# A change to a kernel

A Trainium2 kernel in raw Bass. Each change is traced through the code before it is run; then its result is given, and at the end why.

## The inputs

From the reference program:

~~~python
D_MODEL = 1024
BATCH = 1
SEQ = 1024
DEPTH = 2
DEC_BATCH = 8
DEC_SEQ = 4
PAST_LEN = 8192
PAGE_SIZE = 128
N_MIXERS = 2
BRANCH = D_MODEL
HEAD_DIM = 128
N_HEADS = BRANCH // HEAD_DIM
HEAD_DK = HEAD_DIM
HEAD_DV = HEAD_DIM
CONV_W = 3
HGRN_CHUNK = 64
N_CONV_LAYERS = (DEPTH + 1) // 2
N_HGRN_LAYERS = DEPTH // 2
RMS_EPS = 1e-6
LOG_F_FLOOR = -20.0
kernel_name = "hybrid_shortconv_hgrn2_decode_step"
_drawn_inputs = setup_inputs
def setup_inputs(seed: int = 0) -> dict:
    key = jax.random.key(seed)
    ks = jax.random.split(key, 11)
    E = BRANCH
    return {
        "x_prompt": jax.random.normal(ks[0], (BATCH, SEQ, D_MODEL), jnp.float32),
        "x_sample": jax.random.normal(ks[1], (DEC_BATCH, DEC_SEQ, D_MODEL), jnp.float32),
        "state_conv": jax.random.normal(ks[2], (N_CONV_LAYERS, DEC_BATCH, CONV_W - 1, E), jnp.float32),
        "state_hgrn": 0.5 * jax.random.normal(ks[3], (N_HGRN_LAYERS, DEC_BATCH, N_HEADS, HEAD_DK, HEAD_DV), jnp.float32),
        "norm_pre": 1.0 + 0.05 * jax.random.normal(ks[4], (DEPTH, D_MODEL), jnp.float32),
        "w_in": jax.random.normal(ks[5], (DEPTH, D_MODEL, 4 * E), jnp.float32) * D_MODEL ** -0.5,
        "conv_w": jax.random.normal(ks[6], (N_CONV_LAYERS, CONV_W, E), jnp.float32) * CONV_W ** -0.5,
        "hgrn_lb_logits": 0.5 * jax.random.normal(ks[7], (N_HGRN_LAYERS, E), jnp.float32),
        "hgrn_onorm": 1.0 + 0.05 * jax.random.normal(ks[8], (N_HGRN_LAYERS, HEAD_DV), jnp.float32),
        "w_out": jax.random.normal(ks[9], (DEPTH, E, D_MODEL), jnp.float32) * E ** -0.5,
        "norm_post": 1.0 + 0.05 * jax.random.normal(ks[10], (DEPTH, D_MODEL), jnp.float32),
    }
def setup_inputs(seed=0):
    import zlib
    import numpy as np
    out = dict(_drawn_inputs(seed))
    spreads = {}
    factors = {}
    for name, (base, spread) in spreads.items():
        noise = np.random.default_rng([zlib.crc32(name.encode()), seed]).standard_normal(out[name].shape)
        drawn = base * np.exp(spread * noise) if base else spread * noise
        out[name] = __import__('jax').numpy.asarray(drawn.astype(out[name].dtype))
    for name, factor in factors.items():
        out[name] = (out[name] * factor).astype(out[name].dtype)
    return out
~~~

## The kernel

This version passes the check below. Parts that the changes do not touch are left out, as marked.

~~~python
from contextlib import ExitStack
import concourse.bass as bass
from concourse import mybir
F32 = mybir.dt.float32
F32R = mybir.dt.float32r
U8 = mybir.dt.uint8
ALU = mybir.AluOpType
ACT = mybir.ActivationFunctionType
AX = mybir.AxisListType
P = 128
D = 1024
KT = D // P
NP = 1024
NB, NS = 8, 4
NSAMP = NB * NS
T = NP + NSAMP
CH = T // 3
NCH = 3
CK = NP // P
EPS = 1e-6
F_FLOOR = 2.061153622438558e-09
QSCALE = float(P) ** -0.5
B4 = 4
LEVELS = (4, 8, 16, 32, 64)
# ... lines 25 to 27 left out
HT, QT = T // 2, T // 4
# ... lines 29 to 33 left out
class Events:
    def __init__(self, sem, names):
        self.sem, self.names = sem, list(names)
        self.index = {n: k for k, n in enumerate(self.names)}
        self.cursor = 0
    def now(self, name):
        assert self.names[self.cursor % len(self.names)] == name, (name, self.names[self.cursor % len(self.names)])
        self.cursor += 1
        return self.sem
    def many(self, *names):
        for n in names:
            self.now(n)
        return self.sem, len(names)
    def at(self, round_, name):
        return round_ * len(self.names) + self.index[name] + 1
def build(nc, x_prompt, x_sample, state_conv, state_hgrn, norm_pre, w_in, conv_w, lb_logits, onorm,
          w_out, norm_post, y_prompt, y_sample, conv_p, conv_s, hgrn_p, hgrn_s):
    ctx = ExitStack()
    with ctx:
        def sb(name, shape, dt=F32):
            return ctx.enter_context(nc.sbuf_tensor(name, shape, dt))
        def sem(name):
            return ctx.enter_context(nc.semaphore(name))
# ... lines 57 to 63 left out
        arena = sb("arena", [P, ARENA])
# ... lines 65 to 158 left out
        r_am = pl.take(CK * P)
        r_kt = pl.take((CK + 1) * P)
        r_K = pl.take(T)
        r_Q, r_f, r_q, r_kr, r_vr, r_g = [pl.take(T) for _ in range(6)]
# ... lines 163 to 174 left out
        lbh = sb("lbh", [P, 2])
        r_o = r_kr
        r_sq = r_Q
# ... lines 178 to 182 left out
        o_t = rows_at(5 * D + 224 + T)
        o_g = rows_at(8 * T + 64)
        o_tr = [rows_at(8 * T + 64 + (1 + i) * D) for i in range(2)]
        assert 8 * T + 64 + 3 * D <= ARENA
        def o_part(i, half):
            rows = (wraw[:, 0].rearrange("p k c -> p (k c)"), wraw[:, 1].rearrange("p k c -> p (k c)"), r_q, r_vr)[i]
            return rows[:, half * HALF:(half + 1) * HALF]
        bank = [ctx.enter_context(nc.psum_tensor(f"bank{i}", [P, 512], F32)) for i in range(8)]
        x1_dram = nc.dram_tensor("x1_scratch", (T, D), F32, kind="Internal").ap()
        h1_dram = nc.dram_tensor("h1_scratch", (P, KT, T), F32, kind="Internal").ap()
        o_dram = nc.dram_tensor("o_scratch", (KT - 2, P, T), F32, kind="Internal").ap()
# ... lines 194 to 199 left out
        pool_ev = Events(sem("pool_ev"), ["id0", "id"] + [f"m{m}{s}" for m in MASKED for s in "abc"]
                         + [f"b{g}{s}" for g in range(3) for s in "abc"] + ["d0", "d1", "d2", "qb0"])
        S_AN = Events(sem("start_act_norm"), ["sq", "sd"])
        S_AT = Events(sem("start_act_split"), ["hi"])
        S_DN = Events(sem("start_dve_norm"), ["rs", "xn"])
        S_DT = Events(sem("start_dve_split"), ["ta", "tb"])
        S_LO = Events(sem("start_dve_lo"), ["lo"])
        T_DVE = Events(sem("sums_dve"), ["t1", "t3", "l5", "l7", "t2", "t4", "l6", "l4"])
        T_ACT = Events(sem("sums_act"), ["h5", "h7", "h6", "h4"])
        S_PE = Events(sem("start_pe"), ["ta", "tb"])
        eps_set = sem("eps_set")
        K_PE, K_DVE, K_ACT = sem("const_pe"), sem("const_dve"), sem("const_act")
        F_DVE = Events(sem("first_dve"), ["st", "cw", "a0", "a1", "a2", "last", "o"])
        W_HI = Events(sem("block_hi"), PRODUCTS)
        W_LO = Events(sem("block_lo"), ["s3", "s1", "m1", "m2", "s2", "s4", "m6", "m7", "m5", "m4", "m3"])
        M_PE = Events(sem("block_product"), [f"{m}{q}" for m in PRODUCTS for q in range(2)])
        C_ACT = Events(sem("conv_act"), [f"{s}{side}{q}" for side in "ab" for s in ("m1", "u2", "m7") for q in range(2)]
                       + ["g1", "g0"])
        PAIR = [f"c{x}{{}}{q}" for x in ("11", "22", "21") for q in range(2)]
        C_DVE = Events(sem("conv_dve"), [n.format("a") for n in PAIR] + ["u0", "u10", "u11", "st", "cw", "a0", "a1", "a2", "last"]
                       + [n.format("b") for n in PAIR[0:2]] + ["acc0"] + [n.format("b") for n in PAIR[2:]])
        O_DVE = Events(sem("conv_out_dve"), ["acc10", "acc11", "o"])
# ... lines 222 to 224 left out
        A_PO = Events(sem("out_act"), ["s0", "s1", "sd1", "sq", "sd2"])
        V_PO = Events(sem("out_dve"), ["t0", "ms", "t1", "rs", "x1", "rs2", "xn"])
        P_TR = Events(sem("turn_pe"), ["ta", "tb"])
        V_TR = Events(sem("turn_dve"), ["ga", "gb", "lo"])
        A_TR = Events(sem("turn_act"), ["hi"])
        A_P2 = Events(sem("out2_act"), ["s0", "s1", "sd1"])
        V_P2 = Events(sem("out2_dve"), ["t0", "ms", "t1", "rs", "x"])
        first_half_x = sem("first_half_x")
        V_Y = Events(sem("out2_sum"), ["y0", "y1"])
        PR = Events(sem("rec_pe"), ["vt", "dg", "L4", "kst", "L8", "os", "L16", "us", "L32", "L64",
# ... lines 235 to 241 stand in the diff
        H_ACT = Events(sem("pair_act"), [f"{w}{q}" for q in QUARTER for w in ("m1", "u2", "m7", "u4", "x")])
        H_DVE = Events(sem("pair_dve"), [f"{w}{q}" for q in QUARTER for w in ("c11", "c22", "c21")])
        H_HI = Events(sem("pair_hi"), PRODUCTS)
# ... lines 245 to 251 stand in the diff
        lb_set = sem("lb_set")
# ... lines 253 to 259 stand in the diff
        g_in = sem("norm_post_in")
        xr_in = [sem(f"residual_in{i}") for i in range(3)]
        stored = [sem(f"rows_stored{i}") for i in range(3)]
        cout = sem("conv_out")
        NW1 = 4
# ... lines 265 to 273 left out
        def wsrc(w, col):
            return w[:, bass.ds(col, P)].rearrange("(k p) c -> p k c", p=P)
        def emptied(n):
            return n + 1
        def bank_use(n):
# ... lines 279 to 285 stand in the diff
        def raw_in(p, slot):
            return 16 * p + (368, 352)[slot]
        SPLIT_OUT = {4: (1, 2), 5: (3,), 6: (4,), 7: (5,), 8: (6, 7)}
        def rows_of(i):
            return P if i < CK else NSAMP
# ... lines 291 to 293 left out
        def _(sp):
# ... lines 295 to 318 left out
            def load_pair(n, side, first=False):
                p = 2 * n + side
                for slot, t in ((0, 1 + 2 * side), (1, 2 * side)):
# ... lines 322 to 324 left out
                    else:
                        sp.wait_ge(W_LO.sem, W_LO.at(p - 1, ("m4", "m3")[slot]))
# ... lines 327 to 342 left out
            for k in range(KT):
                if k < 2:
                    sp.wait_ge(W_LO.sem, W_LO.at(LASTP, ("m4", "m3")[k]))
# ... lines 346 to 386 left out
            def load_tiles(n, side):
                p = 2 * n + side
                for slot, col in ((0, (ZC, FC + P)[side]), (1, (QC + P, VC + P)[side])):
                    src = wsrc(w_in[1], n * P + col)
                    sp.wait_ge(H_LO.sem, H_LO.at(p - 1, ("m4", "m3")[slot]))
# ... lines 392 to 396 left out
            def load_head(h):
                sp.dma_start(o_back[:, (2 * h + 1) * T:(2 * h + 2) * T], o_dram[h]).then_inc(o_in[h], 16)
            for k in range(KT):
                if k == 0:
                    sp.wait_ge(H_LO.sem, H_LO.at(LASTH, "m4"))
                    load_w(NW3, wrows(w_out[1], O_SEQ[0]), 0, None, False)
                    sp.wait_ge(H_LO.sem, H_LO.at(LASTH, "m3"))
# ... lines 404 to 490 left out
        def _(pe):
# ... lines 492 to 526 left out
            def first_group(g):
# ... lines 528 to 533 left out
                cols = slice(q % 2 * QT, (q % 2 + 1) * QT)
# ... lines 535 to 559 left out
            def pair_products(j, side, first=False):
# ... lines 561 to 589 left out
                block_product(p, "m6", X, False, lambda q: pe.wait_ge(C_ACT.sem, C_ACT.at(j - 1, f"m1{s}{q}")))
                block_product(p, "m7", Z_BANKS, True, z_free)
                block_product(p, "m5", X, False, lambda q: pe.wait_ge(C_ACT.sem, C_ACT.at(j - 1, f"u2{s}{q}")))
                if first and side == 0:
                    pe.wait_ge(T_DVE.sem, T_DVE.at(0, "l4"))
                block_product(p, "m4", Z_BANKS, False, lambda q: pe.wait_ge(C_ACT.sem, C_ACT.at(j - 1, f"m7{s}{q}")))
                block_product(p, "m3", X, False, lambda q: pe.wait_ge(C_DVE.sem, C_DVE.at(j - 1, f"c22{s}{q}")))
# ... lines 597 to 601 left out
            pe.wait_ge(C_DVE.sem, C_DVE.at(KT - 2, "last"))
# ... lines 603 to 666 left out
            def level(h, m):
# ... lines 668 to 678 left out
                mm.then_inc(PR.now(f"L{m}"), 1)
# ... lines 680 to 685 left out
            def rec(h, s, last):
# ... lines 687 to 695 left out
                    nc.tensor.transpose(bank[7][0:STK, 128:256], r_vt[:, CK * P:CK * P + STK], ident[:, :]).then_inc(PR.now("vt"), 1)
# ... lines 697 to 708 left out
                elif s == 5:
                    pe.wait_ge(VR.sem, VR.at(h, "w4"))
                    level(h, 8)
                    pe.wait_ge(AR.sem, AR.at(h, "kts"))
# ... lines 713 to 719 left out
                    mm.then_inc(PR.now("os"), 1)
                elif s == 6:
                    pe.wait_ge(VR.sem, VR.at(h, "w8"))
                    level(h, 16)
                    pe.wait_ge(AR.sem, AR.at(h, "vt"))
# ... lines 725 to 727 left out
                    mm.then_inc(PR.now("us"), 1)
                elif s == MID:
                    pe.wait_ge(VR.sem, VR.at(h, "w16"))
                    level(h, 32)
                elif s == 7:
                    pe.wait_ge(VR.sem, VR.at(h, "w32"))
                    level(h, 64)
                elif s == 8:
                    pe.wait_ge(VR.sem, VR.at(h, "w64"))
                    for c in range(CK):
                        mm = nc.tensor.transpose(bank[5 + c // 4][:, tokens(c % 4)], r_K[:, tokens(c)], ident[:, :])
                    mm.then_inc(PR.now("kt"), 1)
                elif s == 9:
                    pe.wait_ge(AR.sem, AR.at(h, "kt"))
# ... lines 742 to 744 left out
                    mm.then_inc(PR.now("u"), 1)
                elif s == 10:
                    pe.wait_ge(VR.sem, VR.at(h, f"s{CK - 1}"))
                    for c in range(CK):
                        dst = bank[3 + c // 4][:, tokens(c % 4)]
# ... lines 750 to 752 left out
                        if c % 4 == 3:
                            mm.then_inc(PR.now(f"o{c // 4}"), 1)
            def pair_quarter(j, g, last, first=False):
# ... lines 756 to 799 left out
                pe.wait_ge(H_ACT.sem, H_ACT.at(p, f"m7{q}"))
# ... lines 801 to 836 left out
            def last_z(name, q):
                cols = slice(q * QT, (q + 1) * QT)
# ... lines 839 to 855 left out
            pe.wait_ge(Z_ACT.sem, Z_ACT.at(0, "a0"))
# ... lines 857 to 862 left out
            pe.wait_ge(Z_ACT.sem, Z_ACT.at(0, "a1"))
# ... lines 864 to 895 left out
        def _(act):
            A = nc.scalar.activation
            def split_hi(s, half, used, dst=None):
                act.wait_ge(w_in_s[s], (half + LOADED) * 16)
                act.wait_ge(proj_done, used)
                A(wsplit[:, s, 0] if dst is None else dst, wraw[:, s], ACT.Copy).then_inc(w_hi, 1)
            def normalise(i):
# ... lines 903 to 909 left out
                A(small[0:r, 16 + i:17 + i], small[0:r, i:i + 1], ACT.Sqrt, bias=eps[0:r, :],
                  scale=1.0 / D).then_inc(S_AN.now("sd"), 1)
            def first_hi(t):
# ... lines 913 to 915 left out
                A(wsplit[:, t % 2, 0], wraw[:, t % 2], ACT.Copy).then_inc(w_hi, 1)
# ... lines 917 to 952 left out
            def sums_hi(name, event, dst):
# ... lines 954 to 957 left out
                A(B_OP[dst][0], h_raw[:, kk * KH:(kk + 1) * KH, tt * HT:(tt + 1) * HT],
                  ACT.Copy).then_inc(T_ACT.now(name), 1)
            def block_hi(p, name, first=False):
# ... lines 961 to 964 left out
                elif name in ("m6", "m7", "m5", "m3"):
                    act.wait_ge(W_LO.sem, W_LO.at(p, {"m6": "s2", "m7": "s3", "m5": "s1", "m3": "s4"}[name]))
# ... lines 967 to 972 left out
                A(w_block(name)[0], A_RAW[name], ACT.Copy).then_inc(W_HI.now(name), 1)
# ... lines 974 to 987 left out
            def move(j, what, s, banks, product, dst, guard):
                p = 2 * j - 2 + "ab".index(s)
                for q in range(2):
# ... lines 991 to 993 left out
                    A(dst[:, q * QT:(q + 1) * QT], bank[banks[q]][:, 0:QT], ACT.Copy).then_inc(C_ACT.now(f"{what}{s}{q}"), 1)
            def conv_pair(j, side, first=False, last=False):
# ... lines 996 to 1029 left out
                if side:
                    act.wait_ge(C_DVE.sem, C_DVE.at(j - 1, "c22b1"))
                    A(o_raw[:, bass.ds(j * T + HT, HT)], c_gate[:, HT:], ACT.Silu).then_inc(C_ACT.now("g1"), 1)
                if following:
                    block_hi(p + 1, "m4")
                if side:
                    act.wait_ge(C_DVE.sem, C_DVE.at(j - 1, "c21b1"))
                    A(o_raw[:, bass.ds(j * T, HT)], c_gate[:, 0:HT], ACT.Silu).then_inc(C_ACT.now("g0"), 1)
            def conv_o_hi(k):
# ... lines 1039 to 1043 left out
                A(planes(reg_a)[0][:, k], o_raw[:, k * T:(k + 1) * T], ACT.Copy).then_inc(oc_hi, 1)
            def out_hi(k):
# ... lines 1046 to 1048 left out
                A(wout_tile(reg_b, k)[0].rearrange("p (k c) -> p k c", k=KT), wraw[:, n % 2], ACT.Copy).then_inc(w_hi, 1)
# ... lines 1050 to 1060 left out
            for half in range(2):
                act.wait_ge(tail_pe, 2)
                A(c_last18[0:18, half * 512:(half + 1) * 512], bank[6 + half][0:18, :], ACT.Copy).then_inc(tail_act, 1)
            def square(src, dst, ev, name, col, r):
                A(dst[0:r, :], src, ACT.Square, accum_out=small[0:r, col:col + 1]).then_inc(ev.now(name), 1)
            def col(n, what):
                return 8 * (n % 2) + ("a", "b", "ms", "sd", "rs", "ms2", "sd2", "rs2").index(what)
            def root(n, src, dst, r, scale=1.0 / D):
                return A(small[0:r, col(n, dst):col(n, dst) + 1], small[0:r, col(n, src):col(n, src) + 1], ACT.Sqrt,
                         bias=eps[0:r, :], scale=scale)
# ... lines 1071 to 1078 left out
            def turned_hi(i):
                r = rows_of(i)
                act.wait_ge(V_TR.sem, V_TR.at(i, "gb"))
                A(planes(reg_a)[0][:, :, i * P:i * P + r], o_tr[i % 2].rearrange("p (k t) -> p k t", k=KT)[:, :, 0:r],
                  ACT.Copy).then_inc(A_TR.now("hi"), 1)
            def evac(kind, c, done):
                act.wait_ge(proj_done, done)
                src = bank[c][:, 0:CH]
                cols = slice(c * CH, (c + 1) * CH)
                if kind == "q":
                    A(r_q[:, cols], src, ACT.Silu).then_inc(bank_free[c], 1)
                elif kind == "v":
                    A(r_vr[:, cols], src, ACT.Copy).then_inc(bank_free[c], 1)
                else:
                    A(r_f[:, cols], src, ACT.Sigmoid)
                    A(r_kr[:, cols], src, ACT.Sigmoid, scale=-1.0).then_inc(bank_free[c], 1)
# ... lines 1095 to 1098 left out
            for i in range(TT):
                r = rows_of(i)
                act.wait_ge(V_PO.sem, V_PO.at(i, "ms"))
                root(i, "ms", "sd", r).then_inc(A_PO.now("sd1"), 1)
# ... lines 1103 to 1116 left out
            turned_hi(TT - 1)
            def turn_hi(h):
                act.wait_ge(o_rdy, h + 1)
                A(reg_b[:, h * 2 * T:h * 2 * T + T], r_o, ACT.Copy).then_inc(o_hi, 1)
            def back_hi(n):
# ... lines 1122 to 1127 stand in the diff
                    if last is not None:
                        act.wait_ge(s0_out, h * 16)
                    act.dma_start(states, state_hgrn[0, :, bass.ds(h, 1)].rearrange("b h k v -> k (b h) v")).then_inc(s0_in, 16)
                    act.wait_ge(PR.sem, PR.at(h, "vt"))
                    A(v_stk[0:STK, :], bank[7][0:STK, P:2 * P], ACT.Copy).then_inc(AR.now("vh"), 1)
                    for half in range(2):
                        ins = A(r_vt[:, half * 512:(half + 1) * 512], bank[5 + half][:, :], ACT.Copy)
                    ins.then_inc(AR.now("vt"), 1)
                    if final:
                        turn_hi(last)
                    elif last is not None:
                        act.wait_ge(o_rdy, last + 1)
                        act.dma_start(o_dram[bass.ds(last, 1)].rearrange("h p t -> p (h t)"), r_o).then_inc(o_st, 16)
                elif s == 4:
                    act.wait_ge(PR.sem, PR.at(h, "kst"))
                    act.wait_ge(pool_rec, h + 1)
                    A(kv_stk[0:STK, CK * P:], bank[7][0:STK, 0:P], ACT.Copy).then_inc(AR.now("kts"), 1)
                elif s == 5:
                    act.wait_ge(PR.sem, PR.at(h, "os"))
                    A(r_os[0:NSAMP, :], bank[7][0:NSAMP, 0:P], ACT.Copy).then_inc(AR.now("os"), 1)
# ... lines 1148 to 1154 stand in the diff
                    act.wait_ge(PR.sem, PR.at(h, "kt"))
                    for half in range(2):
                        ins = A(r_kt[:, half * 512:(half + 1) * 512], bank[5 + half][:, :], ACT.Copy)
                    ins.then_inc(AR.now("kt"), 1)
                elif s == 10:
                    act.wait_ge(PR.sem, PR.at(h, "o1"))
                    for half in range(2):
                        A(r_sq[:, half * 512:(half + 1) * 512], bank[3 + half][:, :], ACT.Square).then_inc(AR.now(f"sq{half}"), 1)
                elif s == 11:
                    act.wait_ge(VR.sem, VR.at(h, "r1"))
                    A(small[:, 16:16 + CK], small[:, 0:CK], ACT.Sqrt, bias=eps[:, :], scale=1.0 / P).then_inc(AR.now("sd"), 1)
                    A(small[0:NSAMP, 16 + CK:17 + CK], small[0:NSAMP, CK:CK + 1], ACT.Sqrt, bias=eps[0:NSAMP, :],
                      scale=1.0 / P).then_inc(AR.now("sds"), 1)
                    act.wait_ge(VR.sem, VR.at(h, f"s{CK - 1}"))
                    act.dma_start(hgrn_p[0, 0, bass.ds(h, 1)].rearrange("h k v -> k (h v)"),
                                  r_sc[:, (CK - 1) * P:CK * P]).then_inc(sp_out, 16)
            def token_top(name, event, done=None):
                act.wait_ge(H_SUM.sem, H_SUM.at(0, event))
                src = {"m6": T_B22, "m7": T_B12, "m5": T_B11, "m4": T_B21}[name]
                if name == "m5":
                    act.wait_ge(H_SUM.sem, H_SUM.at(0, "l7"))
                if name == "m4":
                    act.wait_ge(H_SUM.sem, H_SUM.at(0, "l5"))
                A(H_OP[name][0], src, ACT.Copy).then_inc(H_TOP.now(f"h{name[1]}"), 1)
            def pair_hi(p, name, first=False):
                if name in ("m1", "m2"):
                    act.wait_ge(w_in_s[1], raw_in(p, 1))
                elif name == "m4":
                    act.wait_ge(w_in_s[0], raw_in(p, 0))
                else:
                    act.wait_ge(H_LO.sem, H_LO.at(p, {"m6": "s2", "m7": "s3", "m5": "s1", "m3": "s4"}[name]))
                if not first:
                    act.wait_ge(H_PE.sem, H_PE.at(p - 1, f"{name}1"))
                else:
                    act.wait_ge(proj_done, G_IN2 + (6 if name in ("m1", "m2") else 9))
                A(h_block(name)[0], H_RAW[name], ACT.Copy).then_inc(H_HI.now(name), 1)
            def both(ap, q):
                return ap.rearrange("p (h q t) -> p h q t", h=2, q=2)[:, :, q, :]
            def forget(h, q):
                act.wait_ge(H_DVE.sem, H_DVE.at(2 * h - 1, f"c21{q}"))
# ... lines 1195 to 1207 stand in the diff
                if n == 6:
                    for k in range(3):
                        act.wait_ge(stored[k], 48)
                    act.wait_ge(V_TR.sem, V_TR.at(TT - 1, "lo"))
                    act.wait_ge(h_st[0], 80)
# ... lines 1213 to 1215 left out
                if n == 4:
                    split_hi(0, (NW2 + 2) // 2 + 1, G_IN2 + 5)
                    token_top("m6", "t2")
                if n == 5:
                    for name in ("m1", "m2"):
                        pair_hi(0, name, True)
                    token_top("m7", "t3")
                if n == 6:
                    token_top("m5", "t1")
                if n == 7:
                    token_top("m4", "t4")
            for name in PRODUCTS[2:]:
                pair_hi(0, name, True)
# ... lines 1229 to 1236 stand in the diff
                X, Y, Z = H_BANKS[g]
                top, low = ((r_q, r_g), (r_vr, r_kr))[side]
                first_half, second_half = slice(q * QT, (q + 1) * QT), slice(HT + q * QT, HT + (q + 1) * QT)
                before = (p, 0) if q else (p - 1, 1)
# ... lines 1241 to 1246 stand in the diff
                    if last is not None or g:
                        act.wait_ge(H_DVE.sem, H_DVE.at(before[0], f"c21{before[1]}"))
                    A(mv_u2, bank[X][:, 0:QT], ACT.Copy).then_inc(H_ACT.now(f"u2{q}"), 1)
                elif name == "m7":
                    A(mv_m7, bank[Z][:, 0:QT], ACT.Copy).then_inc(H_ACT.now(f"m7{q}"), 1)
                elif name == "m5":
                    if g == 0 and last is not None:
                        act.wait_ge(o_rdy, last + 1)
                    if g == 2:
                        act.wait_ge(VR.sem, VR.at(j - 1, "k"))
                        if last is not None:
                            act.wait_ge(o_st, 16 * (j - 1))
                    A(low[:, second_half], bank[X][:, 0:QT], ACT.Copy).then_inc(H_ACT.now(f"u4{q}"), 1)
                else:
                    A(top[:, second_half], bank[X][:, 0:QT], ACT.Copy).then_inc(H_ACT.now(f"x{q}"), 1)
            def silus(j):
                act.wait_ge(H_DVE.sem, H_DVE.at(2 * j - 2, "c211"))
                act.wait_ge(H_ACT.sem, H_ACT.at(2 * j - 2, "x1"))
                A(r_q, r_q, ACT.Silu).then_inc(FN.now("s"), 1)
                A(r_g, r_g, ACT.Silu).then_inc(FN.now("g"), 1)
            def iteration(j, last, final=False):
                for g in range(4):
                    for name in PRODUCTS:
# ... lines 1270 to 1276 stand in the diff
                            silus(j)
                        if (g, name) == (3, "m6"):
                            if final:
                                act.wait_ge(w_in_s[1], raw_in(LASTH + 1, 1))
# ... lines 1281 to 1291 stand in the diff
                iteration(j, j - 2)
            iteration(KT - 1, KT - 3, True)
            def move_parts(first, last):
                for n in range(first, last):
                    act.wait_ge(part_done, n + 1)
                    A(o_part(n // 2, n % 2), bank[n % 3][:, :], ACT.Copy).then_inc(part_moved, 1)
            def split_out(k):
                act.wait_ge(w_in_s[k % 2], raw_in(LASTH + 1 + k % 2 + k // 2, k % 2))
                act.wait_ge(Z_PE.sem, Z_PE.at(0, "x1"))
                A(wout_tile(reg_a, k)[0].rearrange("p (k c) -> p k c", k=KT), wraw[:, k % 2], ACT.Copy).then_inc(w_hi, 1)
            def z_sum(q):
                act.wait_ge(Z_PE.sem, Z_PE.at(0, f"a{q}"))
                A(h_mv[:, q * QT:(q + 1) * QT], bank[(0, 2)[q]][:, 0:QT], ACT.Copy).then_inc(Z_ACT.now(f"a{q}"), 1)
            def z_gate(q):
                act.wait_ge(Z_PE.sem, Z_PE.at(0, f"x{q}"))
                act.wait_ge(o_rdy, KT - 1)
# ... lines 1308 to 1314 stand in the diff
            z_gate(1)
            act.wait_ge(Z_DVE.sem, Z_DVE.at(0, "b1"))
# ... lines 1317 to 1322 stand in the diff
                for k in SPLIT_OUT.get(s, ()):
                    split_out(k)
                if s == 9:
                    act.wait_ge(w_lo, NW3 + KT)
# ... lines 1327 to 1346 left out
            for n in range(TT):
# ... lines 1348 to 1350 left out
                root(n, "ms", "sd", r).then_inc(A_P2.now("sd1"), 1)
        @block.vector
        def _(dve):
            V = nc.vector
            def split_lo(count, s, dst=None, hi=None):
                dve.wait_ge(w_hi, count)
                d, h = (wsplit[:, s, 1], wsplit[:, s, 0]) if dst is None else (dst, hi)
# ... lines 1358 to 1365 left out
            def normalise(i):
                r = P if i < 8 else NSAMP
                dve.wait_ge(S_AN.sem, S_AN.at(i, "sd"))
# ... lines 1369 to 1374 left out
            def token_lo(q):
                dve.wait_ge(S_AT.sem, S_AT.at(q, "hi"))
                cols = slice(q % 2 * QT, (q % 2 + 1) * QT)
                for kk in range(2):
                    op = B_OP[(("m1", "m4"), ("m2", "m3"))[kk][q // 2]]
                    ins = V.tensor_tensor(op[1][:, :, cols], h_raw[:, kk * KH:(kk + 1) * KH, q * QT:(q + 1) * QT],
# ... lines 1381 to 1428 left out
            def taps(j, ev, round_):
# ... lines 1430 to 1436 left out
                V.tensor_scalar(accs, us[:, :, 0:NS], c_w[:, 0:1], None, ALU.mult).then_inc(ev.now("a0"), 1)
# ... lines 1438 to 1448 left out
            def sums_lo(name, hi_name, src, dst):
                dve.wait_ge(T_ACT.sem, T_ACT.at(0, hi_name))
                V.tensor_tensor(B_OP[dst][1], src, B_OP[dst][0].bitcast(F32), ALU.subtract).then_inc(T_DVE.now(name), 1)
            def block_sums(p, *names):
                for name in names:
# ... lines 1454 to 1460 left out
                    elif name == "s2":
                        dve.wait_ge(W_LO.sem, W_LO.at(p, "m2"))
# ... lines 1463 to 1485 left out
            for q in range(NQ):
                dve.wait_ge(proj_done, 2 * NQ + q + 1)
                cols = slice(q * QT, (q + 1) * QT)
                V.tensor_tensor(c_acc[:, cols], bank[J0_BANK[q]][:, 0:QT], c_acc[:, cols], ALU.mult).then_inc(bank_free[q], 1)
# ... lines 1490 to 1501 left out
            V.tensor_tensor(o_raw[:, 0:T], o_raw[:, 0:T], c_acc, ALU.mult).then_inc(F_DVE.now("o"), 1)
            def combine(j, what, s, moved, product, banks, dst, src):
                p = 2 * j - 2 + "ab".index(s)
                for q in range(2):
                    dve.wait_ge(C_ACT.sem, C_ACT.at(j - 1, f"{moved}{s}{q}"))
                    dve.wait_ge(M_PE.sem, M_PE.at(p, f"{product}{q}"))
                    cols = slice(q * QT, (q + 1) * QT)
                    V.tensor_tensor(dst[:, cols], src[:, cols], bank[banks[q]][:, 0:QT],
                                    ALU.add).then_inc(C_DVE.now(f"{what}{s}{q}"), 1)
            def conv_o_lo(k):
                dve.wait_ge(oc_hi, k + 1)
                hi, lo = planes(reg_a)
                V.tensor_tensor(lo[:, k], o_raw[:, k * T:(k + 1) * T], hi[:, k].bitcast(F32), ALU.subtract).then_inc(oc_lo, 1)
# ... lines 1515 to 1517 left out
            def last_half(j):
                for q in range(2):
                    dve.wait_ge(M_PE.sem, M_PE.at(2 * j - 1, f"m3{q}"))
                    cols = slice(HT + q * QT, HT + (q + 1) * QT)
# ... lines 1522 to 1528 left out
            def conv_pair(j, side, first=False, last=False):
# ... lines 1530 to 1540 left out
                else:
                    for q in range(2):
                        dve.wait_ge(M_PE.sem, M_PE.at(p - 1, f"m3{q}"))
# ... lines 1544 to 1592 left out
            def scaled_y(n, r, V_ev, A_ev, sources, x_ready, split=False):
# ... lines 1594 to 1601 left out
                V.reciprocal(col(n, "rs", r), col(n, "sd", r)).then_inc(V_ev.now("rs"), 1)
# ... lines 1603 to 1607 left out
                part = slice(HALF if split else 0, D)
                return V.scalar_tensor_tensor(o_x[n % 3][0:r, part], o_t[0:r, part], col(n, "rs", r), o_x[n % 3][0:r, part],
                                              ALU.mult, ALU.add)
            def turned(i):
                r = rows_of(i)
                dst = o_tr[i % 2].rearrange("p (k t) -> p k t", k=KT)
# ... lines 1614 to 1617 left out
                for half, (name, g_name) in enumerate((("ta", "ga"), ("tb", "gb"))):
# ... lines 1619 to 1622 left out
                    V.tensor_tensor(dst[:, 4 * half:4 * half + 4, 0:r], src, g, ALU.mult).then_inc(V_TR.now(g_name), 1)
# ... lines 1624 to 1656 left out
            def level(h, m):
                dve.wait_ge(VR.sem, VR.at(h, f"u{m // 2}"))
                dve.wait_ge(PR.sem, PR.at(h, f"L{m}"))
                nb = NP // (2 * m)
                kl, _ = pairs(r_K[:, 0:NP], m)
                _, qr = pairs(r_Q[:, 0:NP], m)
                tt = r_tt[:, 0:NP // 2].rearrange("p (b two r) -> p b two r", two=2, r=m // 2)[:, :, :, 0]
                tl, tr = tt[:, :, 0], tt[:, :, 1]
# ... lines 1665 to 1682 stand in the diff
                return ap.rearrange("p (b n) -> p b n", n=n)[:, :, i]
            def prepare(h):
                if h is not 0:
                    dve.wait_ge(H_ACT.sem, H_ACT.at(2 * h - 1, "x1"))
                V.tensor_copy(r_vt[:, CK * P:CK * P + STK].rearrange("p (g t) -> p g t", g=3),
                              r_vr[:, NP:].unsqueeze(1).broadcast_to([P, 3, NSAMP])).then_inc(VR.now("v3"), 1)
                dve.wait_ge(FN.sem, FN.at(h, "a1"))
                V.tensor_scalar(r_f, r_f, F_FLOOR, None, ALU.max).then_inc(VR.now("f"), 1)
                dve.wait_ge(VR.sem, VR.at(h, "f"))
                V.tensor_tensor(r_tt[:, :], every(r_f, 2, 0), every(r_f, 2, 1), ALU.mult).then_inc(VR.now("tt"), 1)
                if h is not 0:
                    dve.wait_ge(sp_out, h * 16)
                V.tensor_scalar(r_K, r_kr, lbh[:, 1:2], None, ALU.mult).then_inc(VR.now("k"), 1)
            def lower_bound(h):
                V.tensor_copy(lbh[:, :].unsqueeze(2), lb[:, :, bass.ds(h, 1)]).then_inc(lb_set, 1)
            def gate(h):
                dve.wait_ge(ot_done, h + 1)
                if h is not KT - 1:
                    dve.wait_ge(FN.sem, FN.at(h + 1, "g"))
# ... lines 1702 to 1704 left out
                for a, b, src in ((0, 512, bank[5][:, :]), (512, NP, bank[6][:, :]), (NP, T, bank[7][:, 256:256 + NSAMP])):
                    ins = V.scalar_tensor_tensor(r_o[:, a:b], src, cst[:, ONRM:ONRM + 1], r_g[:, a:b], ALU.mult, ALU.mult)
                ins.then_inc(o_rdy, 1)
            def turn_lo(n):
                h = O_SEQ[n]
                dve.wait_ge(o_hi, n + 1)
                low = o_back[:, (2 * h + 1) * T:(2 * h + 2) * T]
                V.tensor_tensor(reg_b[:, (2 * h + 1) * T:(2 * h + 2) * T], r_o if h >= KT - 2 else low,
                                reg_b[:, 2 * h * T:2 * h * T + T].bitcast(F32), ALU.subtract).then_inc(o_lo, 1)
            def rec(h, s, last):
                one, two, three = [r_am[:, i * (T // B4):(i + 1) * (T // B4)] for i in range(3)]
                f1, f2, f3 = [every(r_f, B4, i) for i in (1, 2, 3)]
                t1 = every(r_tt[:, :], 2, 1)
                if s == 0:
                    if last is not None:
                        gate(last)
                    dve.wait_ge(VR.sem, VR.at(h, "tt"))
                    V.tensor_tensor(one, f1, t1, ALU.mult).then_inc(VR.now("g3"), 1)
# ... lines 1723 to 1726 left out
                    V.tensor_tensor(three, one, f1, ALU.mult).then_inc(VR.now("it"), 1)
                    dve.wait_ge(VR.sem, VR.at(h, "it"))
                    V.tensor_tensor(one, three, f3, ALU.mult).then_inc(VR.now("i2"), 1)
                elif s == 0.5:
                    dve.wait_ge(FN.sem, FN.at(h, "Q"))
                    dve.wait_ge(VR.sem, VR.at(h, "i2"))
                    for ap, i, factor, name in ((r_Q, 0, two, "q0"), (r_Q, 2, f2, "q2"), (r_Q, 3, t1, "q3"),
                                                (r_K, 0, f1, "k0"), (r_K, 2, one, "k2"), (r_K, 3, three, "k3")):
                        V.tensor_tensor(every(ap, B4, i), every(ap, B4, i), factor, ALU.mult).then_inc(VR.now(name), 1)
                elif s == 1:
                    dve.wait_ge(PR.sem, PR.at(h, "vt"))
                    dve.wait_ge(AR.sem, AR.at(h, "vh"))
                    third = slice(2 * NSAMP, 3 * NSAMP)
# ... lines 1740 to 1742 left out
                elif s == 3:
                    dve.wait_ge(PR.sem, PR.at(h, "dg"))
                    dve.wait_ge(VR.sem, VR.at(h, "k3"))
                    for half in range(2):
                        ins = V.tensor_tensor(r_am[:, half * 512:(half + 1) * 512].rearrange("p (c t) -> p c t", c=4),
# ... lines 1748 to 1760 left out
                    V.tensor_copy(r_qb[:, :].rearrange("p (b s) -> p b s", b=NB)[:, :, 0:NS],
                                  r_Q[:, NP:].rearrange("p (b s) -> p b s", b=NB)).then_inc(VR.now("qb"), 1)
# ... lines 1763 to 1765 left out
                elif 4 <= s <= 6:
                    level(h, 1 << (s - 2))
                    if s == 4:
                        dve.wait_ge(AR.sem, AR.at(h, "kts"))
# ... lines 1770 to 1776 left out
                elif s == 6.25:
                    dve.wait_ge(PR.sem, PR.at(h, "us"))
# ... lines 1779 to 1781 left out
                    V.tensor_tensor(st, st, tot.unsqueeze(2).broadcast_to([P, NB, P]), ALU.mult).then_inc(VR.now("ss"), 1)
                    dve.wait_ge(VR.sem, VR.at(h, "ss"))
# ... lines 1784 to 1786 left out
                elif s == 9:
                    dve.wait_ge(PR.sem, PR.at(h, "u"))
                    for c in range(CK):
                        cols = slice(c * P, (c + 1) * P)
# ... lines 1791 to 1798 left out
                elif s == 10:
                    for half in range(2):
                        dve.wait_ge(AR.sem, AR.at(h, f"sq{half}"))
                        V.tensor_reduce(small[:, 4 * half:4 * half + 4], r_sq[:, half * 512:(half + 1) * 512]
                                        .rearrange("p (c v) -> p c v", c=4), AX.X, ALU.add).then_inc(VR.now(f"r{half}"), 1)
                elif s == 11:
                    dve.wait_ge(AR.sem, AR.at(h, "sd"))
                    V.reciprocal(small[:, 32:32 + CK], small[:, 16:16 + CK]).then_inc(VR.now("rs"), 1)
                    dve.wait_ge(AR.sem, AR.at(h, "sds"))
# ... lines 1808 to 1825 left out
                    dve.wait_ge(H_LO.sem, H_LO.at(p, "m1"))
# ... lines 1827 to 1829 left out
                    ins = V.tensor_tensor(H_RAW["m7"], A22, A11, ALU.subtract)
# ... lines 1831 to 1856 left out
            token_low("m4", "h4")
# ... lines 1858 to 1866 left out
            def add_c11(j, g):
                side, q = g // 2, g % 2
                p = 2 * j - 2 + side
                top = (r_q, r_vr)[side][:, q * QT:(q + 1) * QT]
                dve.wait_ge(H_ACT.sem, H_ACT.at(p, f"m1{q}"))
                dve.wait_ge(H_PE.sem, H_PE.at(p, f"m2{q}"))
                V.tensor_tensor(top, top, bank[H_BANKS[g][1]][:, 0:QT], ALU.add).then_inc(H_DVE.now(f"c11{q}"), 1)
            def add_c22(j, g):
                side, q = g // 2, g % 2
                p = 2 * j - 2 + side
                low = (r_g, r_kr)[side][:, HT + q * QT:HT + (q + 1) * QT]
                dve.wait_ge(H_ACT.sem, H_ACT.at(p, f"u4{q}"))
                V.tensor_tensor(low, low, mv_m7, ALU.add).then_inc(H_DVE.now(f"c22{q}"), 1)
            def add_c21(j, g):
                side, q = g // 2, g % 2
                p = 2 * j - 2 + side
                low = (r_g, r_kr)[side][:, q * QT:(q + 1) * QT]
                dve.wait_ge(H_PE.sem, H_PE.at(p, f"m4{q}"))
                V.tensor_tensor(low, mv_u2, bank[H_BANKS[g][2]][:, 0:QT], ALU.add).then_inc(H_DVE.now(f"c21{q}"), 1)
            def next_pair(p, name):
# ... lines 1887 to 1890 left out
                elif name == "m2":
                    pair_lo(p, "m2")
# ... lines 1893 to 1896 left out
            def iteration(j, last, final=False):
                h = j - 1
                if last is None:
# ... lines 1900 to 1902 left out
                for g in range(4):
                    for name in PRODUCTS:
                        if name == "m2":
                            add_c11(j, g)
                        elif name == "m5":
                            add_c22(j, g)
                        elif name == "m4":
                            add_c21(j, g)
                        if (g, name) == (0, "m2"):
                            rec(h, 0, last)
                        elif (g, name) == (0, "m4"):
# ... lines 1914 to 1944 stand in the diff
            iteration(KT - 1, KT - 3, True)
            def z_low(q):
                part = slice(q * QT, (q + 1) * QT)
                dve.wait_ge(Z_ACT.sem, Z_ACT.at(0, f"a{q}"))
# ... lines 1949 to 1954 left out
            for s in (0, 0.5, 1):
                rec(KT - 1, s, KT - 2)
# ... lines 1957 to 1960 left out
            for s in range(2, 12):
                if s == 7:
                    rec(KT - 1, 6.25, KT - 2)
                    rec(KT - 1, MID, KT - 2)
                rec(KT - 1, s, KT - 2)
# ... lines 1966 to 2003 left out
~~~

## The check

Each version is built for the chip and then run in the instruction-level simulator with its race detector on. The run must end, and the outputs must be finite and agree with the reference within bounds. A version can fail by a data race, a semaphore race, a deadlock, NaN or inf, wrong values, a read of memory that it has not written, or a refusal by the build. The simulator fills memory that was never written with NaN and refuses most reads of bytes that still belong to an earlier tile.

## Change 1, to the kernel above

~~~diff
--- before.py
+++ after.py
@@ -235,7 +235,7 @@
                                     "kt", "u", "o0", "o1"])
         VR = Events(sem("rec_dve"), ["v3", "f", "tt", "k", "g3", "rr", "i1", "it", "i2", "q0", "q2", "q3", "k0", "k2", "k3",
                                      "vl", "vs", "am", "as", "w2", "u2", "qb", "k3c", "w4", "c4", "u4", "kl", "w8", "c8", "u8",
-                                     "w16", "c16", "u16", "ss", "sn0", "snew", "w32", "c32", "u32", "w64", "c64", "u64"]
+                                     "w16", "c16", "u16", "ss", "sn0", "snew", "w32", "u32", "w64", "u64"]
                     + [f"s{c}" for c in range(CK)] + ["r0", "r1", "rs", "rss", "on0", "on1", "ons"])
         QUARTER = range(2)
         H_PE = Events(sem("pair_product"), [f"{m}{q}" for q in QUARTER for m in PRODUCTS])
@@ -245,7 +245,8 @@
         H_LO = Events(sem("pair_lo"), ["s1", "m1", "s2", "m2", "s3", "s4", "m6", "m7", "m5", "m4", "m3"])
         H_SUM = Events(sem("tokens_dve"), ["t1", "t3", "t2", "l6", "t4", "l7", "l5", "l4"])
         H_TOP = Events(sem("tokens_act"), ["h6", "h7", "h5", "h4"])
-        FN = Events(sem("head_act"), ["s", "g", "f0", "k0", "a0", "Q", "f1", "k1", "a1"])
+        FN = Events(sem("head_act"), ["s", "g", "f0", "a0", "k0", "Q0", "f1", "a1", "k1", "Q"])
+        AR = Events(sem("rec_act"), ["vh", "vt", "kts", "os", "sqs", "c32", "c64", "kt", "sq0", "sq1", "sd", "sds"])
         Z_PE = Events(sem("last_z_pe"), ["a0", "b0", "x0", "a1", "b1", "x1"])
         Z_ACT = Events(sem("last_z_act"), ["a0", "x0", "a1", "x1", "lo"])
         Z_DVE = Events(sem("last_z_dve"), ["b0", "b1"])
@@ -253,7 +254,6 @@
         h_st = [sem(f"rows_turned_stored{i}") for i in range(2)]
         t_in = [sem(f"token_block_in{i}") for i in range(3)]
         o_st, o_in = sem("head_out"), [sem(f"head_back{h}") for h in range(KT - 2)]
-        AR = Events(sem("rec_act"), ["vh", "vt", "kts", "os", "sqs", "kt", "sq0", "sq1", "sd", "sds"])
         pool_rec = sem("rec_pool")
         ot_done, o_rdy, o_hi, o_lo = sem("ot_done"), sem("o_rdy"), sem("o_hi"), sem("o_lo")
         s0_in, s0_out, sp_out = sem("s0_in"), sem("s0_out"), sem("sp_out")
@@ -279,7 +279,7 @@
             return n - KT
         MID = 6.5
         H_BANKS = ((0, 1, 2), (1, 2, 0), (2, 0, 1), (0, 1, 2))
-        REC_AT = {(0, "m2"): 0, (0, "m5"): 1, (1, "m2"): 3, (2, "m1"): 4, (2, "m6"): 5, (2, "m7"): 6, (2, "m4"): MID,
+        REC_AT = {(0, "m2"): 0, (0, "m5"): 1, (1, "m2"): 3, (1, "m3"): 4, (2, "m2"): 5, (2, "m6"): 6, (2, "m5"): MID,
                   (2, "m3"): 7, (3, "m1"): 8, (3, "m2"): 9, (3, "m7"): 10}
         O_SEQ = (6, 0, 1, 2, 3, 4, 5, 7)
         O_SPLIT = {4: (1,), 5: (2,), 6: (3, 4), 7: (5,), 8: (6,)}
@@ -1122,6 +1122,14 @@
                 h = O_SEQ[n]
                 act.wait_ge(o_in[h], 16)
                 A(reg_b[:, h * 2 * T:h * 2 * T + T], o_back[:, (2 * h + 1) * T:(2 * h + 2) * T], ACT.Copy).then_inc(o_hi, 1)
+            def spread(h, m):
+                act.wait_ge(PR.sem, PR.at(h, f"L{m}"))
+                b = bank[3 + LEVELS.index(m) % 2]
+                for i in range(64 // m):
+                    rows, cols = slice(2 * i * m, (2 * i + 1) * m), slice((2 * i + 1) * m, (2 * i + 2) * m)
+                    ins = A(r_am[rows, :].rearrange("p (c t) -> p c t", c=CK)[:, :, cols],
+                            b[0:m, :].rearrange("p (c t) -> p c t", c=CK)[:, :, i * m:(i + 1) * m], ACT.Copy)
+                ins.then_inc(AR.now(f"c{m}"), 1)
             states = r_s.rearrange("p (b v) -> p b v", b=NB)
             def rec(h, s, last, final=False):
                 if s == 1:
@@ -1148,7 +1156,11 @@
                     act.wait_ge(AR.sem, AR.at(h, "os"))
                     A(bank[7][0:NSAMP, P:2 * P], r_os[0:NSAMP, :], ACT.Square,
                       accum_out=small[0:NSAMP, CK:CK + 1]).then_inc(AR.now("sqs"), 1)
+                elif s == MID:
+                    act.wait_ge(VR.sem, VR.at(h, "c16"))
+                    spread(h, 32)
                 elif s == 7:
+                    spread(h, 64)
                     act.wait_ge(VR.sem, VR.at(h, "snew"))
                     act.dma_start(hgrn_s[0, :, bass.ds(h, 1)].rearrange("b h k v -> k (b h) v"), states).then_inc(s0_out, 16)
                 elif s == 8:
@@ -1195,13 +1207,14 @@
                 if q == 0:
                     act.wait_ge(VR.sem, VR.at(h - 1, "k3"))
                 A(both(r_f, q), both(r_kr, q), ACT.Sigmoid).then_inc(FN.now(f"f{q}"), 1)
-                A(both(r_kr, q), both(r_kr, q), ACT.Sigmoid, scale=-1.0).then_inc(FN.now(f"k{q}"), 1)
+            def keep(h, q):
                 act.wait_ge(FN.sem, FN.at(h, f"f{q}"))
                 act.wait_ge(lb_set, h + 1)
                 A(both(r_f, q), both(r_f, q), ACT.Identity, bias=lbh[:, 0:1], scale=lbh[:, 1:2]).then_inc(FN.now(f"a{q}"), 1)
-            def scale_q(h, events):
+                A(both(r_kr, q), both(r_kr, q), ACT.Sigmoid, scale=-1.0).then_inc(FN.now(f"k{q}"), 1)
+            def scale_q(h, a, e, events):
                 act.wait_ge(FN.sem, FN.at(h, "s"))
-                A(r_Q, r_q, ACT.Copy, scale=QSCALE).then_inc(*FN.many(*events))
+                A(r_Q[:, a:e], r_q[:, a:e], ACT.Copy, scale=QSCALE).then_inc(*FN.many(*events))
             def preload(fn):
                 A(small[:, 47:48], eps[:, :], fn)
             for n, (i, c) in enumerate(FIRST):
@@ -1229,8 +1242,8 @@
             for c in range(NCH):
                 act.wait_ge(bank_free[c], emptied(bank_use(NW2) + NCH))
             act.wait_ge(lb_set, 1)
-            A(r_f, r_f, ACT.Identity, bias=lbh[:, 0:1], scale=lbh[:, 1:2]).then_inc(*FN.many("s", "g", "f0", "k0", "a0"))
-            scale_q(0, ("Q", "f1", "k1", "a1"))
+            A(r_f, r_f, ACT.Identity, bias=lbh[:, 0:1], scale=lbh[:, 1:2]).then_inc(*FN.many("s", "g", "f0", "a0", "k0"))
+            scale_q(0, 0, T, ("Q0", "f1", "a1", "k1", "Q"))
             def move(j, g, name, last):
                 side, q = g // 2, g % 2
                 p = 2 * j - 2 + side
@@ -1241,6 +1254,8 @@
                 act.wait_ge(H_PE.sem, H_PE.at(p, f"{name}{q}"))
                 if name == "m1":
                     if g == 0:
+                        act.wait_ge(FN.sem, FN.at(j - 1, "Q0"))
+                    elif g == 1:
                         act.wait_ge(FN.sem, FN.at(j - 1, "Q"))
                     A(top[:, first_half], bank[X][:, 0:QT], ACT.Copy).then_inc(H_ACT.now(f"m1{q}"), 1)
                 elif name == "m6":
@@ -1270,7 +1285,11 @@
                         if name not in ("m2", "m4"):
                             move(j, g, name, last)
                         if (g, name) == (0, "m1") and last is not None:
-                            forget(j - 1, 1)
+                            keep(j - 1, 1)
+                        if (g, name) == (0, "m6") and last is not None:
+                            scale_q(j - 1, QT, T, ("Q",))
+                        if g % 2 and not (final and g == 3) and name != "m3":
+                            pair_hi(2 * j - 2 + (g + 1) // 2, name)
                         if (g, name) in REC_AT:
                             rec(j - 1, REC_AT[g, name], last)
                         if (g, name) == (2, "m5"):
@@ -1281,11 +1300,13 @@
                                 act.wait_ge(H_PE.sem, H_PE.at(LASTH, "m21"))
                                 A(wsplit[:, 1, 0], wraw[:, 1], ACT.Copy).then_inc(w_hi, 1)
                             forget(j, 0)
+                            keep(j, 0)
                             preload(ACT.Sqrt)
-                        if (g, name) == (3, "m5"):
+                        if (g, name) == (3, "m3"):
                             rec(j - 1, 11, last)
-                            scale_q(j, ("Q",))
-                        if g % 2 and not (final and g == 3):
+                            scale_q(j, 0, QT, ("Q0",))
+                            forget(j, 1)
+                        if g % 2 and not (final and g == 3) and name == "m3":
                             pair_hi(2 * j - 2 + (g + 1) // 2, name)
             iteration(1, None)
             with act.Fori(2, KT - 1) as j:
@@ -1308,7 +1329,8 @@
                 A(r_g[:, HT + q * QT:HT + (q + 1) * QT], bank[(0, 2)[q]][:, 0:QT], ACT.Silu).then_inc(Z_ACT.now(f"x{q}"), 1)
             act.wait_ge(H_DVE.sem, H_DVE.at(LASTH, "c211"))
             z_sum(0)
-            forget(KT - 1, 1)
+            keep(KT - 1, 1)
+            scale_q(KT - 1, QT, T, ("Q",))
             z_gate(0)
             z_sum(1)
             rec(KT - 1, 1, KT - 2, True)
@@ -1317,6 +1339,8 @@
             A(r_g[:, 0:HT], r_g[:, 0:HT], ACT.Silu).then_inc(Z_ACT.now("lo"), 1)
             split_out(0)
             for s in range(2, 12):
+                if s == 7:
+                    rec(KT - 1, MID, KT - 2)
                 rec(KT - 1, s, KT - 2)
                 for n in O_SPLIT.get(s, ()):
                     back_hi(n)
@@ -1665,18 +1689,13 @@
                 V.tensor_tensor(qr, qr, tl.unsqueeze(2).broadcast_to([P, nb, m]), ALU.mult)
                 V.tensor_tensor(kl, kl, tr.unsqueeze(2).broadcast_to([P, nb, m]), ALU.mult).then_inc(VR.now(f"w{m}"), 1)
                 b = bank[3 + LEVELS.index(m) % 2]
-                if m >= 32:
-                    for i in range(64 // m):
-                        rows, cols = slice(2 * i * m, (2 * i + 1) * m), slice((2 * i + 1) * m, (2 * i + 2) * m)
-                        dst = r_am[rows, :].rearrange("p (c t) -> p c t", c=CK)[:, :, cols]
-                        ins = V.tensor_copy(dst, b[0:m, :].rearrange("p (c t) -> p c t", c=CK)[:, :, i * m:(i + 1) * m])
-                else:
+                if m < 32:
                     dst = r_am.rearrange("p (c b two r) -> p c b two r", c=CK, two=2, r=m)[:, :, :, 1, :]
                     shape = [P, CK, 64 // m, m]
                     mask = masks[m][:, :].rearrange("p (b r) -> p b r", r=m)
                     ins = V.copy_predicated(dst, mask.unsqueeze(1).broadcast_to(shape),
                                             b[:, :].rearrange("p (c b r) -> p c b r", c=CK, r=m))
-                ins.then_inc(VR.now(f"c{m}"), 1)
+                    ins.then_inc(VR.now(f"c{m}"), 1)
                 dve.wait_ge(VR.sem, VR.at(h, f"w{m}"))
                 V.tensor_tensor(tl, tl, tr, ALU.mult).then_inc(VR.now(f"u{m}"), 1)
             def every(ap, n, i):
@@ -1914,31 +1933,31 @@
                             rec(h, 0.5, last)
                         elif (g, name) == (0, "m3"):
                             rec(h, 1, last)
-                        elif (g, name) == (1, "m6"):
+                        elif (g, name) == (1, "m2"):
                             rec(h, 3, last)
-                        elif (g, name) == (2, "m1"):
+                        elif (g, name) == (1, "m3"):
                             rec(h, 4, last)
                         elif (g, name) == (2, "m2"):
                             lower_bound(j)
+                            rec(h, 5, last)
                         elif (g, name) == (2, "m6"):
-                            rec(h, 5, last)
+                            rec(h, 6, last)
                         elif (g, name) == (2, "m7"):
-                            rec(h, 6, last)
                             rec(h, 6.25, last)
-                        elif (g, name) == (2, "m4"):
+                        elif (g, name) == (2, "m5"):
                             rec(h, MID, last)
                         elif (g, name) == (2, "m3"):
                             rec(h, 7, last)
-                        elif (g, name) == (3, "m6"):
+                        elif (g, name) == (3, "m2"):
                             rec(h, 9, last)
-                        elif (g, name) == (3, "m5"):
-                            rec(h, 10, last)
                         elif (g, name) == (3, "m4"):
                             rec(h, 11, last)
                         if final and (g, name) == (3, "m7"):
                             split_lo(NWZ + 1, 1)
                         if g % 2 and not (final and g == 3):
                             next_pair(2 * j - 2 + (g + 1) // 2, name)
+                        if (g, name) == (3, "m7"):
+                            rec(h, 10, last)
             iteration(1, None)
             with dve.Fori(2, KT - 1) as j:
                 iteration(j, j - 2)
~~~

### Trace

1. The diff, hunk by hunk.
   - VR loses "c32" and "c64".
   - FN is reordered to s, g, f0, a0, k0, Q0, f1, a1, k1, Q (10 names, was 9).
   - AR moves up and gains "c32", "c64" between "sqs" and "kt".
   - REC_AT moves stages 4, 5, 6 and MID earlier.
   - ACT gains `spread`, which copies banks 3/4 into r_am for m = 32, 64, called at MID and 7.
   - `forget` is split into `forget` and `keep`; the affine now precedes the r_kr sigmoid.
   - `scale_q` takes columns; the prologue uses `many` with the new names.
   - `move` for m1 waits on Q0 at g 0 and Q at g 1.
   - The ACT iteration reorders `keep`, `scale_q`, `pair_hi`, `rec` 11 and `forget`.
   - The ACT tail gains `keep`, `scale_q` and MID.
   - DVE `level` drops the m ≥ 32 copies; the DVE iteration moves its stages.

2. FN cursor order on ACT. The prologue issues s, g, f0, a0, k0 and then Q0, f1, a1, k1, Q: ten names in list order, and `now` accepts them. In iteration j, `silus(j)` at (2,"m5") gives s, g. At g 3, m6, `forget(j,0)` gives f0 and `keep(j,0)` gives a0, k0. At (3,"m3"), `scale_q(j,0,QT,("Q0",))` gives Q0 and `forget(j,1)` gives f1. In iteration j+1, `keep(j,1)` after (0,"m1") gives a1, k1, and `scale_q(j,QT,T,("Q",))` after (0,"m6") gives Q. The order holds. With j = 1 and `last` None both are skipped, as the prologue covered head 0. The final iteration j = 7 issues through f1, and the tail adds `keep(KT - 1, 1)` and `scale_q(...,("Q",))`. Round 7 is complete.

3. The wait `FN.at(j - 1, "Q0")` in move m1 of g 0 is met at the end of the previous iteration. For g 1, m1 follows Q, issued after (0,"m6"), on the same engine. m1 at g 0 writes r_q columns 0:QT; the pending Q reads QT:T. At g 0 the later products write top second_half HT:HT+QT (x0) at "m3", after "m6" in program order. PRODUCTS is on a left-out line, but W_HI uses it, and (0,"m3") comes last. Does a wait order x0 behind the read of r_q by Q? The Q read is issued on ACT before x0 on ACT; the x0 write has no direct wait on Q. Waits are cumulative, though: move "m5" of g 0 writes low, not r_q. Move "m3" waits for PE's product m3, which PE issues after its wait for u40, the increment of ACT's move "m5" behind Q, so the later write does not overtake the earlier read. This closes for the write-after-read.

4. DVE `add_c11(j, 0)` writes r_q 0:QT, which Q does not read. At g 1, c11 writes QT:2QT after H_ACT m1 of q 1, which follows Q. Closed.

5. `keep(h, q)`: a{q} reads r_f after the FN f{q} wait, then r_kr gets the scaled sigmoid in place. Is r_kr read by f{q} before k{q} overwrites it? `A(both(r_f, q), both(r_kr, q), Sigmoid)` is complete through the f{q} wait. DVE `prepare` waits `FN.at(h, "a1")`, then clamps r_f, and after a further wait multiplies `r_K` from r_kr. In the old list a1 came last, after k1, so "a1" covered k1. In the new list "a1" is at index 7 and "k1" at index 8, and r_kr is read by `V.tensor_scalar(r_K, r_kr, lbh[:, 1:2], None, ALU.mult)`. The lines between show `VR.at(h,"f")` and, for h not 0, `sp_out`. Is any wait on FN k1 present there? `prepare` is printed in full: none. Its diff context holds no change either.

6. Could another wait supply it? `sp_out ≥ h*16` is incremented by the DMA that ACT issues in `rec(h-1, 11)`, at (3,"m3") of the previous iteration and before f1; it does not follow k1. `H_ACT.at(2h-1,"x1")` for round 2h-1 is x1 of g 3 in iteration h, where j = h; it precedes a1 and k1. `VR f` and `tt` are DVE's own. So r_K's read of r_kr is ordered behind a1 only. k1 follows a1 on ACT and writes `both(r_kr, 1)`, columns QT:2QT and HT+QT:T, while DVE reads all of r_kr.

7. Is timing a rescue? Between a1 and the read DVE runs the clamp over T = 1056 columns, a wait, then `tt`, a product of 528 columns. k1 needs about 528 columns on ACT; by durations it likely finishes first. The Trainium skill's architecture overview says the engines run in parallel and synchronise only through semaphores, so no ordering exists between ACT k1 and the DVE read. A race detector that works from semaphore order reports it whatever the timing. Head 0 is exempt: there k1's event is covered by instruction Q, and r_kr was evacuated before.

8. Does ACT order k1 relative to DVE by an earlier-issued wait? a1's semaphore fires on a1's completion; k1 is issued after it and carries its own increment. A DVE wait for index a1 is satisfied without k1. The next DVE FN wait, `FN.at(h, "Q")` in stage 0.5, follows `prepare`. Where `prepare` is called for later heads is left out, but the v3 event requires it before g3 in round h, and "k" precedes "g3" in VR; stage 0 issues g3 and stage 0.5 comes after. So no FN wait of Q precedes "k".

9. The opposite direction: `forget(j,1)` now precedes the iteration's next start. `forget` writes r_f quarter 1 after H_DVE `c21{1}` of round 2h-1 and, only for q 0, `VR.at(h-1,"k3")`. For q 1, the earlier q 0 wait holds on ACT. `keep` reads lbh after lb_set. Closed.

10. `spread`: at MID, ACT waits VR c16, so r_am's earlier writes are done, then PR L32 and reads bank 3 + 3%2 = 4; m = 64 reads bank 3 after PR L64. Rows for m = 32: i = 0 takes 0:32, i = 1 takes 64:96, sourced from partitions 0:32. For m = 64: 0:64. Starts 0 and 64 are legal, fp32. Level 64's PE write to bank 3 waits VR w64's predecessor w32; the L16 reader c16 is also earlier on DVE. Pool's masked diagonal and PE's readers at stage 10 need AR c64: PE waits AR "kt" at stage 9, after c64 in AR order. Stage 10's o writes bank 3/4, behind the same wait. Closed.

11. AR order on ACT: sqs, c32 at MID, c64 at 7, kt at 8, as listed. REC_AT now has (2,"m5") MID and keeps (2,"m3") 7. The tail calls MID before 7. VR order on DVE: level 32 gives w32, u32, since c is dropped. ss, sn0, snew precede w32 through stage 6.25, then MID. Closed; `rec(h,10)` now follows next_pair at (3,"m7") and precedes 11 at m4.

12. Weighing: the event cursors, bank ownership and spread close. What remains is the read of r_kr by the "k" instruction, guarded by "a1" while k1 has moved behind a1, for every head from 1 on. It is unordered by any printed wait, certain to be unordered on every schedule. The forecast is a data race on r_kr between ACT's k1 and DVE's r_K product.

Verdict before the run: it fails with a data race (chance of passing: 8 in 100).

### Result

The version failed with a data race.

~~~text
RaceCondition: Single-core race (core 0)
READ(arena) without proper synchronization with prior op WRITE(arena) which is Activation instruction #404, but this READ is only synchronized with Activation instructions through #403.
Prior Instruction I-5362 : ACT Activation out=[dt.float32@arena_set+6664:[[11800, 128], [528, 2], [1, 264]]] in=[dt.float32@arena_set+6664:[[11800, 128], [528, 2], [1, 264]], 0, -1, 0] func=ActivationFunctionType.Sigmoid  update:S[head_act]++1
Current Instruction I-7225 : DVE TensorScalarPtr wait:S[sp_out]>=R[DVE_tmp_7222] out=[dt.float32@arena_set+2176:[[11800, 128], [1, 1056]]] in=[dt.float32@arena_set+6400:[[11800, 128], [1, 1056]], dt.float32@lbh_set+1:[[2, 128], [1, 1]]] op0=AluOpType.mult reverse0=False op1=AluOpType.bypass reverse1=False apply_transpose=False is_tensor_scalar_addr=False is_scalar_tensor_tensor=False is_tensor_tensor_scan=False negate_second_output=False  update:S[rec_dve]++1
~~~

## Trying a fix

Steps 5 and 6 found it. Instruction #404 is `k1`, written from column 6664, which is 6400 plus QT; the reader is `r_K` over 1056 columns from 6400. #403 is `a1`, the last ACT event counted. The product needs its own wait for `k1`; the clamp needs only `a1`.

~~~diff
--- before.py
+++ after.py
@@ -1712,4 +1712,5 @@
                 if h is not 0:
                     dve.wait_ge(sp_out, h * 16)
+                dve.wait_ge(FN.sem, FN.at(h, "k1"))
                 V.tensor_scalar(r_K, r_kr, lbh[:, 1:2], None, ALU.mult).then_inc(VR.now("k"), 1)
             def lower_bound(h):
~~~

The wait counts 10 * h + 9, so both halves of `r_kr` are written before the product and before `gate` reuses those bytes as `r_o`. ACT issues `k1` straight after `a1` with nothing awaited between them, so no cycle arises; the prologue covers head 0. The remaining risk is a second fault in the moved stages, whose PE side and some DVE lines are left out, or a hidden reader that still trusts the old order. Chance of passing: 82 in 100.

The patched version passed the check.

The run confirms that a wait for `k1` right before the `r_K` product cures the fault; the patched version was not run on a chip. The clamp and the `tt` product still wait for `a1` alone, so they may still overlap `k1`, and no part of the change is given up. No other printed reader of `r_kr` shows the slip. The moved stages passed only together, none alone.

## Why change 1 failed

The rule is that a read needs synchronisation with the write before it, as the message says; the Trainium skill's architecture overview also calls unsynced access to one memory a real hazard. Before the change the FN list ended `"f1", "k1", "a1"`, so the wait for "a1" in `prepare` counted k1 too, and that protected the read. The missing order is real on a chip; whether k1 would finish late there is not run.

The trace in hindsight. The forecast was right, by the real cause. Steps 5 and 6 decided it, and both recount correctly.

Steps 10 and 8 each hold a false detail. Step 10 says "Pool's masked diagonal"; the printed diagonal write at stage 3 is `V.tensor_tensor(r_am[...` on DVE, by its place in the VR list likely event "am". Step 8 calls the "Q" wait of stage 0.5 the next DVE FN wait after `prepare`; `gate(last)` in stage 0 first waits `FN.at(h + 1, "g")`, which for `last` is the "g" of the same round, ahead of a1, so it does not cover k1 and the conclusion stands.

Step 3 rested on the left-out product order, step 8 on the left-out call site of `prepare`. Step 7's "likely finishes first" is a timing guess, not run, and was rightly given no weight. The patched version, one wait away, passed with `spread`, the FN cursor and the split `scale_q` in place, so for the simulator they do no harm.

To carry over. When a change reorders two instructions on one engine and their names in an event list, check each wait on the name that used to be the later of the two: it no longer covers the instruction moved behind it.
